# A change to a kernel

A Trainium2 kernel in Tile for eight cores. Each change is traced through the code before it is run; then its result is given, and at the end why.

## The inputs

From the reference program:

~~~python
D_MODEL = 1024
BATCH = 1
SEQ = 1024
DEPTH = 2
BLOCK_Q = 128
EPS = 1e-6
MLA_HEADS = 6
MLA_Q_LORA = 384
MLA_KV_LORA = 256
MLA_NOPE = 64
MLA_ROPE = 32
MLA_V = 64
ROPE_THETA = 10000.0
DSA_HEADS = 5
DSA_DIM = 64
IDX_HEADS = 8
IDX_DIM = 64
DSA_TOPK = 256
SB_HEADS = 5
SB_DIM = 64
REL_BUCKETS = 32
REL_MAX_DIST = 128
D_FF = -(-8 * D_MODEL // (3 * 256)) * 256
PLE_DIM = 256
MIX_WIDTH = MLA_HEADS * MLA_V + DSA_HEADS * DSA_DIM + SB_HEADS * SB_DIM
IN_SPLITS = (MLA_Q_LORA, MLA_KV_LORA, MLA_ROPE,
             DSA_HEADS * DSA_DIM, DSA_DIM, DSA_DIM,
             IDX_HEADS * IDX_DIM, IDX_DIM, IDX_HEADS,
             SB_HEADS * SB_DIM, SB_HEADS * SB_DIM, SB_HEADS * SB_DIM)
D_IN = sum(IN_SPLITS)
kernel_name = "hybrid_mla_dsa_stickbreak_trunk"
_drawn_inputs = setup_float32
def setup_float32(seed: int = 0) -> dict:
    key = jax.random.key(0)
    ks = jax.random.split(key, 18)
    f32 = jnp.float32
    nrm = lambda k, shape, scale: jax.random.normal(k, shape, f32) * scale
    gain = lambda k, shape: 1.0 + 0.05 * jax.random.normal(k, shape, f32)
    return {
        "x": nrm(ks[0], (BATCH, SEQ, D_MODEL), 1.0),
        "p": nrm(ks[1], (DEPTH, BATCH, SEQ, PLE_DIM), 1.0),
        "w_in": nrm(ks[2], (DEPTH, D_MODEL, D_IN), D_MODEL ** -0.5),
        "attn_norm": gain(ks[3], (DEPTH, D_MODEL)),
        "mla_q_norm": gain(ks[4], (DEPTH, MLA_Q_LORA)),
        "mla_w_uq": nrm(ks[5], (DEPTH, MLA_Q_LORA, MLA_HEADS * (MLA_NOPE + MLA_ROPE)), MLA_Q_LORA ** -0.5),
        "mla_kv_norm": gain(ks[6], (DEPTH, MLA_KV_LORA)),
        "mla_w_ukv": nrm(ks[7], (DEPTH, MLA_KV_LORA, MLA_HEADS * (MLA_NOPE + MLA_V)), MLA_KV_LORA ** -0.5),
        "rel_bias": nrm(ks[8], (REL_BUCKETS, DSA_HEADS), 0.5),
        "w_o": nrm(ks[9], (DEPTH, MIX_WIDTH, D_MODEL), MIX_WIDTH ** -0.5),
        "ffn_norm": gain(ks[10], (DEPTH, D_MODEL)),
        "w_gate": nrm(ks[11], (DEPTH, D_MODEL, D_FF), D_MODEL ** -0.5),
        "w_up": nrm(ks[12], (DEPTH, D_MODEL, D_FF), D_MODEL ** -0.5),
        "w_down": nrm(ks[13], (DEPTH, D_FF, D_MODEL), D_FF ** -0.5),
        "ple_norm": gain(ks[14], (DEPTH, D_MODEL)),
        "w_ple_gate": nrm(ks[15], (DEPTH, D_MODEL, D_MODEL), D_MODEL ** -0.5),
        "w_ple_proj": nrm(ks[16], (DEPTH, PLE_DIM, D_MODEL), PLE_DIM ** -0.5),
        "final_norm": gain(ks[17], (D_MODEL,)),
    }
def setup_float32(seed=0):
    import zlib
    import numpy as np
    out = dict(_drawn_inputs(seed))
    spreads = {}
    factors = {'mla_q_norm': 8.0, 'mla_kv_norm': 6.962, 'ple_norm': 5.027}
    for name, (base, spread) in spreads.items():
        noise = np.random.default_rng([zlib.crc32(name.encode()), seed]).standard_normal(out[name].shape)
        drawn = base * np.exp(spread * noise) if base else spread * noise
        out[name] = __import__('jax').numpy.asarray(drawn.astype(out[name].dtype))
    for name, factor in factors.items():
        out[name] = (out[name] * factor).astype(out[name].dtype)
    return out
def setup_inputs():
    return {k: jnp.asarray(v).astype(jnp.bfloat16) for k, v in setup_float32(0).items()}
~~~

## The kernel

This version passes the check below.

~~~python
import math
import numpy as np
import ml_dtypes
from concourse import bass, mybir
from concourse.libnrt import PhysicalAddress
from concourse.replica_groups import get_dma_mask_from_physical, logical_to_physical_core_id
BF = mybir.dt.bfloat16
F16 = mybir.dt.float16
F32 = mybir.dt.float32
AF = mybir.ActivationFunctionType
ALU = mybir.AluOpType
AX = mybir.AxisListType
NEG = -30000.0
EPS = 1e-6
TOPK = 256
NIT = 13
NR = 17
GROUPS = [list(range(8))]
def send_mask(logical, node):
    root = logical_to_physical_core_id(logical - logical % 8, node)
    return root, get_dma_mask_from_physical(logical_to_physical_core_id(logical, node), root)
REG = {}
for _half, _js in ((0, (0, 2, 4)), (1, (1, 3, 5, 6, 7))):
    _o = 0
    for _j in _js:
        REG[_j] = (_half, _o, 16 * (8 - _j))
        _o += 16 * (8 - _j)
WIN_CHUNKS = (
    (928, 1184), (1632, 1704), (1120, 1376), (1376, 1632), (2024, 2280), (2280, 2536), (416, 672), (256, 512),
    (0, 256), "ukv", (2536, 2664), "uq", (1704, 1960), (1960, 2024), (672, 928),
)
def input_shard_spec():
    return {}
def _constants():
    l = np.arange(128)
    pos = np.stack([128 * (l // 16) + 16 * c + l % 16 for c in range(8)])
    k = np.arange(1024)
    cm = np.where(k[None, None, :] <= pos[:, :, None], 0.0, -NEG).astype(np.float16)
    kk = np.arange(128)
    r = np.arange(16)
    ok = np.stack([kk[:, None] < 16 * c + r[None, :] for c in range(8)])
    sm = np.concatenate([np.where(ok, 0.0, NEG), ok], axis=2).astype(np.float16)
    half = 16
    inv = 10000.0 ** (-np.arange(half, dtype=np.float32) / half)
    ang = pos[:, :, None].astype(np.float32) * inv.astype(np.float32)
    cos, sin = np.cos(ang), np.sin(ang)
    rope = np.concatenate([cos, cos, -sin, sin], axis=-1).astype(np.float32)
    d = np.maximum(1135 - np.arange(2160), 0)
    df = np.maximum(d, 1).astype(np.float32)
    large = 16 + (np.log(df / np.float32(16)) / np.float32(math.log(8.0)) * np.float32(16)).astype(np.int32)
    bucket = np.where(d < 16, d, np.minimum(large, 31))
    onehot = (bucket[None, :] == np.arange(32)[:, None]).astype(ml_dtypes.bfloat16)
    ident = np.eye(128, dtype=np.float16)
    ntri = -(kk[:, None] >= kk[None, :]).astype(np.float16)
    nones = -np.ones((128, 128), np.float16)
    misc = np.concatenate([ident, ntri, nones], axis=1)
    return cm, sm, rope, onehot, misc
def kernel(tc, ins, outs):
    nc = tc.nc
    cm_np, sm_np, rope_np, onehot_np, misc_np = _constants()
    cm_d = nc.inline_tensor(cm_np, name="c_mask")
    sm_d = nc.inline_tensor(sm_np, name="s_mask")
    rope_d = nc.inline_tensor(rope_np, name="rope_t")
    oh_d = nc.inline_tensor(onehot_np, name="onehot_t")
    misc_d = nc.inline_tensor(misc_np, name="misc_t")
    bias_d = nc.dram_tensor("bias_scratch", [16 * 5 * 2064 + 64], F16)
    pid = nc.sync.partition_id()
    from contextlib import ExitStack, contextmanager
    with ExitStack() as es:
        const = es.enter_context(tc.sbuf_pool(name="const", bufs=1))
        ring = es.enter_context(tc.sbuf_pool(name="ring", bufs=NR))
        big = es.enter_context(tc.sbuf_pool(name="big", bufs=1))
        act = es.enter_context(tc.sbuf_pool(name="act", bufs=1))
        work = es.enter_context(tc.sbuf_pool(name="work", bufs=2))
        ps = {}
        @contextmanager
        def psum_phase(name, **bufs):
            with ExitStack() as st_:
                ps.clear()
                for tag, n in bufs.items():
                    ps[tag] = st_.enter_context(tc.psum_pool(name="ps%s_%s" % (name, tag), bufs=n))
                yield
        def S():
            return ps["S"].tile([128, 2, 512], F32, name="S")
        def T(dt=F16):
            return ps["T"].tile([128, 1024], dt, name="T")
        def TF():
            return ps["T"].tile([128, 512], F32, name="T")
        def R():
            return ps["R"].tile([128, 512], F32, name="R")
        def O():
            return ps["O"].tile([128, 512], F32, name="O")
        def O2():
            return ps["Q"].tile([128, 2, 512], F32, name="Q")
        def flat(t):
            return t[:].rearrange("p a b -> p (a b)")
        def core_rows(ap):
            return ap.rearrange("(j c r) d -> c j r d", j=8, c=8)[bass.ds(pid, 1)].rearrange("c j r d -> (c j) r d")
        wst = {}
        def wtile():
            return ring.tile([128, 2048], BF, name="w")
        xb = work.tile([128, 1024], BF, name="xb", tag="jk")
        nc.sync.dma_start(out=xb[:], in_=core_rows(ins["x"][0]))
        misc = const.tile([128, 384], F16, name="misc")
        nc.sync.dma_start(out=misc[:], in_=misc_d[:, :])
        ident, ntri, nones = misc[:, 0:128], misc[:, 128:256], misc[:, 256:384]
        gA = const.tile([128, 1024], BF, name="gA")
        def load_gA(i):
            nc.sync.dma_start(out=gA[:], in_=ins["attn_norm"][i].rearrange("(o d) -> o d", o=1).to_broadcast([128, 1024]))
        load_gA(0)
        gC = const.tile([128, 640], BF, name="gC")
        def load_gC(i):
            nc.sync.dma_start(out=gC[:, 0:384], in_=ins["mla_q_norm"][i].rearrange("(o d) -> o d", o=1).to_broadcast([128, 384]))
            nc.sync.dma_start(out=gC[:, 384:640], in_=ins["mla_kv_norm"][i].rearrange("(o d) -> o d", o=1).to_broadcast([128, 256]))
        def load_win(i, t, chunks, get):
            w = ins["w_in"][i].rearrange("(k p) f -> p k f", p=128)
            for c in chunks:
                if c == "ukv":
                    t[c] = get()[:, 0:1536].rearrange("p (k f) -> p k f", k=2)
                    nc.sync.dma_start(out=t[c], in_=ins["mla_w_ukv"][i].rearrange("(k p) f -> p k f", p=128))
                elif c == "uq":
                    t[c] = get()[:, 0:1728].rearrange("p (k f) -> p k f", k=3)
                    nc.sync.dma_start(out=t[c], in_=ins["mla_w_uq"][i].rearrange("(k p) f -> p k f", p=128))
                else:
                    a, b = c
                    v = get()[:, 0 : 8 * (b - a)].rearrange("p (k f) -> p k f", k=8)
                    nc.sync.dma_start(out=v, in_=w[:, :, a:b])
                    t[c] = v
            return t
        def wcols(win, a, m):
            for c, v in win.items():
                if isinstance(c, tuple) and c[0] <= a and a + m <= c[1]:
                    return v[:, :, a - c[0] : a - c[0] + m]
            raise KeyError((a, m))
        win = load_win(0, {}, WIN_CHUNKS[:8], wtile)
        rope = const.tile([128, 64], F32, name="rope")
        nc.scalar.dma_start(out=rope[:], in_=rope_d[:, :, :][bass.ds(nc.scalar.partition_id(), 1)].rearrange("c p f -> (c p) f"))
        cmask = const.tile([128, 1024], F16, name="cmask")
        smask = const.tile([128, 32], F16, name="smask")
        rb = const.tile([32, 5], BF, name="rb")
        p_t = const.tile([128, 2, 256], BF, name="p_t")
        g_rows = const.tile([48, 128], BF, name="g_rows")
        def load_consts():
            nc.sync.dma_start(out=cmask[:], in_=cm_d[:, :, :][bass.ds(pid, 1)].rearrange("c p f -> (c p) f"))
            nc.sync.dma_start(out=smask[:], in_=sm_d[:, :, :][bass.ds(pid, 1)].rearrange("c p f -> (c p) f"))
            oh = wtile()[0:32, :]
            nc.sync.dma_start(out=oh, in_=oh_d[:, :][:, bass.ds(112 - pid * 16, 2048)])
            nc.sync.dma_start(out=rb[:], in_=ins["rel_bias"][:, :])
            for i in range(2):
                nc.sync.dma_start(out=p_t[:, i, :], in_=core_rows(ins["p"][i, 0]))
            for nm, o in (("ffn_norm", 0), ("ple_norm", 32)):
                nc.sync.dma_start(out=g_rows[o : o + 16, :], in_=ins[nm][:, :].rearrange("i (k p) -> (i k) p", p=128))
            wst["oh"] = oh
        identb = const.tile([128, 128], BF, name="identb")
        nc.vector.tensor_copy(identb[:], ident)
        h = const.tile([128, 1024], F32, name="h")
        wz = const.tile([128, 512], BF, name="wz")
        nc.gpsimd.memset(wz[:], 0.0)
        def warm(out, n):
            for _ in range(n):
                nc.tensor.matmul(out, lhsT=wz[:, 0:128], rhs=wz[:], start=True, stop=True)
        half_neg = const.tile([128, 2], F32, name="half_neg")
        nc.gpsimd.memset(half_neg[:], -0.5)
        ones32 = const.tile([128, 128], F32, name="ones32")
        nc.gpsimd.memset(ones32[:], 1.0)
        gT = const.tile([128, 48], F32, name="gT")
        sp = big.tile([128, 5, 2, 288], F16, name="sp")
        RT = big.tile([128, 5, 2, 288], F16, name="RT")
        mineV1 = act.tile([128, 384], F16, name="mineV1")
        mineV2 = act.tile([128, 384], F16, name="mineV2")
        dqP = const.tile([128, 5, 128], F16, name="dqP")
        sqP = const.tile([128, 5, 128], F16, name="sqP")
        qT = const.tile([128, 2, 768], F16, name="qT")
        kM = big.tile([128, 8, 6, 128], F16, name="kM")
        cmin = const.tile([128, 1024], F16, name="cmin")
        bias = const.tile([128, 5, 1024], F16, name="bias")
        pT = const.tile([128, 2, 2, 128], BF, name="pT")
        pw = const.tile([128, NIT, 2], F32, name="pw")
        def setup_mid():
            for t in range(NIT):
                w = 0.47 * 0.5 ** (t + 1)
                nc.gpsimd.memset(pw[:, t, 0:1], -w if t < NIT - 1 else -2.0 * w)
                nc.gpsimd.memset(pw[:, t, 1:2], w if t < NIT - 1 else 0.0)
            for t in (dqP, sqP):
                nc.gpsimd.memset(t[:], 0.0)
            nc.gpsimd.memset(qT[96:128], 0.0)
            nc.vector.memset(kM[96:128], 0.0)
        def setup_bias():
            v_sb = ring.tile([128, 2048], F16, name="w")[0:5, :]
            for q in range(4):
                o = 512 * q
                b = R()
                nc.tensor.matmul(b[0:5, :], lhsT=rb[:, :], rhs=wst["oh"][:, o : o + 512], start=True, stop=True)
                if q % 2:
                    nc.vector.tensor_scalar(v_sb[:, o : o + 512], b[0:5, :], -1.0, None, op0=ALU.mult)
                else:
                    nc.scalar.activation(v_sb[:, o : o + 512], b[0:5, :], AF.Copy, scale=-1.0)
            base = bias_d[:]
            dst = bass.AP(tensor=base.tensor, offset=0, ap=[[2064, 5], [5 * 2064 + 1, 16], [1, 2048]])
            nc.sync.dma_start(out=dst, in_=v_sb.unsqueeze(1).to_broadcast([5, 16, 2048]))
            for j in range(8):
                src = bass.AP(tensor=base.tensor, offset=1023 - 128 * j, ap=[[5 * 2064, 16], [2064, 5], [1, 1024]])
                nc.sync.dma_start(out=bias[16 * j : 16 * j + 16, :, :], in_=src)
        def setup_late():
            tp = T(BF)
            for o in (0, 32):
                nc.tensor.transpose(tp[:, o : o + 16], g_rows[o : o + 16, :], identb[o : o + 16, o : o + 16])
                nc.vector.tensor_copy(gT[:, o : o + 16], tp[:, o : o + 16])
            for i in range(2):
                for k in range(2):
                    nc.tensor.transpose(tp[:, 128 + 256 * i + 128 * k : 256 + 256 * i + 128 * k], p_t[:, i, 128 * k : 128 * k + 128], identb[:])
            nc.vector.tensor_copy(pT[:].rearrange("p i a b -> p (i a b)"), tp[:, 128:640])
        def rstd_of(ms, n=1, extra=None, post=1.0):
            a = work.tile([128, 2], F32, name="rs_a")
            b = work.tile([128, 2], F32, name="rs_b")
            nc.vector.tensor_scalar(a[:, 0:n], ms, EPS if extra is None else extra, 0.0 if extra is None else EPS, op0=ALU.add, op1=ALU.add)
            if post != 1.0:
                nc.vector.tensor_scalar(a[:, 0:n], a[:, 0:n], post, None, op0=ALU.mult)
            nc.gpsimd.tensor_tensor(b[:, 0:n], a[:, 0:n], half_neg[:, 0:n], op=ALU.pow)
            return b
        def square_half(src, n):
            f = slice(512 * n, 512 * n + 512)
            if n == 0:
                wst["sq"] = work.tile([128, 1024], F16, name="junk", tag="jk"), work.tile([128, 2], F32, name="ms")
            junk, ms = wst["sq"]
            nc.scalar.activation(junk[:, f], src[:, f], AF.Square, scale=1.0 / 32.0, accum_out=ms[:, n : n + 1])
        def row_rstd(post=1.0, src=h, squared=False):
            if not squared:
                for n in range(2):
                    square_half(src, n)
            ms = wst["sq"][1]
            return rstd_of(ms[:, 0:1], 1, ms[:, 1:2], post)
        def gain_T(goff, add):
            hT = act.tile([128, 8, 128], F16, name="hT", tag="hT", bufs=2)
            hn = work.tile([128, 1024], F16, name="hn", tag="jk")
            for n in range(2):
                f = slice(512 * n, 512 * n + 512)
                nc.vector.tensor_tensor(h[:, f], h[:, f], add[n], op=ALU.add)
                nc.scalar.activation(hn[:, f], h[:, f], AF.Copy)
            for n in range(2):
                tp = T()
                for k in range(4):
                    nc.tensor.transpose(tp[:, 128 * k : 128 * k + 128], hn[:, 512 * n + 128 * k : 512 * n + 128 * k + 128], ident)
                nc.vector.tensor_tensor(hT[:, 4 * n : 4 * n + 4, :], tp[:, 0:512].rearrange("p (k t) -> p k t", k=4), gT[:, goff + 4 * n : goff + 4 * n + 4].unsqueeze(2).to_broadcast([128, 4, 128]), op=ALU.mult)
            return hT
        def norm_T_split(i):
            src = xb if i == 0 else h
            rs = row_rstd(1.0, src, i == 1)
            hg = work.tile([128, 1024], F32, name="hg", tag="rcd", bufs=1) if i == 0 else wst["hg"]
            hi = work.tile([128, 1024], F16, name="hi", tag="jk")
            lo = work.tile([128, 1024], F16, name="lo", tag="jk")
            if i == 0:
                for n in range(2):
                    f = slice(512 * n, 512 * n + 512)
                    nc.vector.tensor_tensor(hg[:, f], src[:, f], gA[:, f], op=ALU.mult)
                warm(O()[:], 18)
            nc.vector.tensor_scalar(hi[:, 0:512], hg[:, 0:512], rs[:, 0:1], None, op0=ALU.mult)
            nc.scalar.activation(hi[:, 512:1024], hg[:, 512:1024], AF.Copy, scale=rs[:, 0:1])
            hT = act.tile([128, 8, 128], F16, name="hT", tag="hT", bufs=2)
            hTl = act.tile([128, 8, 128], F16, name="hTl", tag="hT", bufs=2)
            def tr(src, dst, first):
                for n in range(2):
                    tp = T()
                    for k in range(4):
                        nc.tensor.transpose(tp[:, 128 * k : 128 * k + 128], src[:, 512 * n + 128 * k : 512 * n + 128 * k + 128], ident)
                    tv = tp[:, 0:512].rearrange("p (k t) -> p k t", k=4)
                    if n == 0 and first:
                        nc.vector.tensor_copy(dst[:, 0:4, :], tv)
                    else:
                        nc.scalar.activation(dst[:, 4 * n : 4 * n + 4, :], tv, AF.Copy)
            tr(hi, hT, True)
            for n in range(2):
                f = slice(512 * n, 512 * n + 512)
                nc.vector.scalar_tensor_tensor(lo[:, f], hg[:, f], rs[:, 0:1], hi[:, f], op0=ALU.mult, op1=ALU.subtract)
            if i == 0:
                nc.gpsimd.tensor_copy(h[:], xb[:])
                nc.gpsimd.memset(RT[:], 0.0)
            return hT, hTl, lambda: tr(lo, hTl, False)
        def layer(i, win):
            ENG = mybir.EngineType
            with tc.manual_schedule(engines={ENG.PE, ENG.DVE, ENG.Activation, ENG.Pool}), ExitStack() as phase:
                wst["phase"] = phase
                phase.enter_context(psum_phase("a%d" % i, R=4, T=2, O=2))
                if i == 0:
                    setup_mid()
                hT, hTl, lo_part = norm_T_split(i)
                def projT(out, a, m):
                    wv = wcols(win, a, m)
                    for k in range(8):
                        nc.tensor.matmul(out, lhsT=wv[:, k, :], rhs=hT[:, k, :], start=(k == 0), stop=(k == 7))
                def evac(dst, src, heads, scale):
                    for s in range(2):
                        d = dst[64 * s : 64 * s + 64, s:heads:2, :]
                        v = src[64 * s : 64 * s + 64, 0 : 128 * len(range(s, heads, 2))].rearrange("p (h l) -> p h l", l=128)
                        nc.scalar.activation(d, v, AF.Copy, scale=scale)
                def keys4(ap, n):
                    return ap.rearrange("p c (j r) -> p j c r", j=8)[:, 4 * n : 4 * n + 4]
                kI = big.tile([128, 8, 2, 128], F16, name="kI")
                kS = big.tile([128, 8, 3, 128], F16, name="kS")
                v1 = big.tile([128, 8, 384], F16, name="v1")
                vM = big.tile([128, 8, 384], F16, name="vM")
                mineK = act.tile([128, 5, 128], F16, name="mineK")
                mineKT = act.tile([96, 6, 128], F16, name="mineKT")
                with tc.collective(replica_groups=GROUPS, shared_outs=[kI[:], kS[:], v1[:], kM[0:96], vM[:]], sems=5) as cc:
                    attention(i, win, hT, hTl, lo_part, projT, evac, keys4, kI, kS, v1, vM, mineK, mineKT, cc)
            with tc.manual_schedule(engines={ENG.PE, ENG.DVE, ENG.Activation}), psum_phase("f%d" % i, R=4, T=2, Q=1):
                return ffn(i)
        def attention(i, win, hT, hTl, lo_part, projT, evac, keys4, kI, kS, v1, vM, mineK, mineKT, cc):
            s_kI, s_kM, s_vM, s_kS, s_v1 = cc.sems
            psk = TF()
            projT(psk[0:64, 0:128], 1632, 64)
            projT(psk[0:64, 128:256], 992, 64)
            nc.vector.tensor_copy(flat(mineK[0:64, 0:2, :]), psk[0:64, 0:256])
            nc.scalar.activation(flat(mineK[64:128, 0:2, :]), psk[0:64, 0:256], AF.Copy)
            n_kI = cc.remote_dma_broadcast_einops(kI[:], mineK[:, 0:2, :], remote_sem=s_kI, repeat="R p h l -> S p R h l")
            def held():
                w = wtile()
                nc.gpsimd.tensor_copy(w[0:1, 0:1], mineK[0:1, 0, 0:1])
                return w
            if i == 0:
                load_gC(0)
            load_win(i, win, WIN_CHUNKS[8:12], held)
            if i == 0:
                nc.gpsimd.tensor_copy(cmask[0:1, 0:1], mineK[0:1, 0, 0:1])
                load_consts()
            load_win(i, win, WIN_CHUNKS[12:], held)
            iqT = act.tile([128, 4, 128], F16, name="iqT")
            psi = O()
            for t in range(4):
                projT(psi[:, 128 * t : 128 * t + 128], 1120 + 128 * t, 128)
            nc.scalar.activation(flat(iqT), psi[:], AF.Copy)
            lo_part()
            psk = TF()
            for t in range(3):
                projT(psk[:, 128 * t : 128 * t + 128], 2024 + 128 * t, 128)
            nc.scalar.activation(flat(mineK[:, 2:5, :]), psk[:, 0:384], AF.Copy)
            cc.wait_inc(s_kI, n_kI, acquire=[kI[:]])
            ps1 = [TF(), TF()]
            def c_proj(n, o, a, m, ks=16):
                wv = wcols(win, a, m)
                for k in range(ks):
                    nc.tensor.matmul(ps1[n][:, o : o + m], lhsT=(hT if k < 8 else hTl)[:, k % 8, :], rhs=wv[:, k % 8, :], start=(k == 0), stop=(k == ks - 1))
            c_proj(1, 288, 1696, 8, 8)
            iw = work.tile([128, 8], F32, name="iw")
            nc.vector.tensor_scalar(iw[:], ps1[1][:, 288:296], 8.0 ** -0.5 * 0.125, None, op0=ALU.mult)
            diagw = work.tile([128, 8, 128], F16, name="diagw", bufs=1)
            for t in range(8):
                nc.vector.tensor_scalar(diagw[:, t, :], ident, iw[:, t : t + 1], None, op0=ALU.mult)
            c_proj(1, 128, 512, 160)
            c_proj(1, 0, 384, 128)
            if i == 0:
                warm(ps1[0][:], 3)
            junk = work.tile([128, 1024], F16, name="junk", tag="jk")
            ms = work.tile([128, 2], F32, name="ms")
            nc.scalar.activation(junk[:, 384:640], ps1[1][:, 0:256], AF.Square, scale=1.0 / 16.0, accum_out=ms[:, 1:2])
            rs_kv = rstd_of(ms[:, 1:2])
            ms2 = work.tile([128, 2], F32, name="ms")
            isc_ps = [O(), O()]
            rels = {}
            def idx_score(t):
                n, hp = t // 4, t % 4
                pr = [R(), R()]
                rel = rels[t] = [work.tile([128, 512], F16, name="rel0", tag="P", bufs=3), work.tile([128, 512], F16, name="rel1", tag="bsel", bufs=2)]
                for s in range(2):
                    lo = 64 * s
                    nc.tensor.matmul(pr[s][:], lhsT=iqT[lo : lo + 64, hp, :], rhs=keys4(kI[lo : lo + 64, :, 0, :], n), start=True, stop=True)
                nc.scalar.activation(rel[0][:], pr[0][:], AF.Relu)
                nc.vector.tensor_scalar(rel[1][:], pr[1][:], 0.0, None, op0=ALU.max)
            def idx_sum(t):
                n, hp = t // 4, t % 4
                for s in range(2):
                    nc.tensor.matmul(isc_ps[n][:], lhsT=diagw[:, 2 * hp + s, :], rhs=rels[t][s][:], start=(hp == 0 and s == 0), stop=(hp == 3 and s == 1))
            cn = work.tile([128, 640], F32, name="cn", tag="rcd", bufs=1)
            ch = work.tile([128, 2, 640], F16, name="ch", bufs=1)
            cT = work.tile([128, 2, 640], F16, name="cT", bufs=1)
            kr = work.tile([128, 3, 32], F32, name="kr", bufs=1)
            qk = work.tile([128, 18, 96], F16, name="qk", bufs=1)
            def c_norm(ps, f, m, r):
                nc.vector.scalar_tensor_tensor(cn[:, f], ps[:, 0:m], r, gC[:, f], op0=ALU.mult, op1=ALU.mult)
                nc.scalar.activation(ch[:, 0, f], cn[:, f], AF.Copy)
            def c_low(f):
                nc.vector.tensor_tensor(ch[:, 1, f], cn[:, f], ch[:, 0, f], op=ALU.subtract)
            def c_tr(o, m, eng):
                tp = T()
                for u in range(2):
                    for k in range(m // 128):
                        nc.tensor.transpose(tp[:, m * u + 128 * k : m * u + 128 * k + 128], ch[:, u, o + 128 * k : o + 128 * k + 128], ident)
                d = cT[:, :, o : o + m]
                v = tp[:, 0 : 2 * m].rearrange("p (u f) -> p u f", u=2)
                if eng == 0:
                    nc.vector.tensor_copy(d, v)
                else:
                    nc.scalar.activation(d, v, AF.Copy)
            KV, Q = slice(384, 640), slice(0, 384)
            def k_rope():
                krp = ps1[1][:, 256:288]
                nc.vector.tensor_tensor(kr[:, 0, :], krp, rope[:, 0:32], op=ALU.mult)
                nc.vector.tensor_tensor(kr[:, 1, 0:16], krp[:, 16:32], rope[:, 32:48], op=ALU.mult)
                nc.vector.tensor_tensor(kr[:, 1, 16:32], krp[:, 0:16], rope[:, 48:64], op=ALU.mult)
                nc.vector.tensor_tensor(kr[:, 2, :], kr[:, 0, :], kr[:, 1, :], op=ALU.add)
                nc.vector.tensor_copy(qk[:, 0:6, 64:96], kr[:, 2:3, :].to_broadcast([128, 6, 32]))
            def ukv(n):
                pskv = TF()
                for u in range(2):
                    for k in range(2):
                        nc.tensor.matmul(pskv[:, 0:384], lhsT=cT[:, u, 384 + 128 * k : 512 + 128 * k], rhs=win["ukv"][:, k, 384 * n : 384 * n + 384], start=(u == 0 and k == 0), stop=(u == 1 and k == 1))
                pkv = pskv[:, 0:384].rearrange("p (h e) -> p h e", h=3)
                nc.scalar.activation(qk[:, 3 * n : 3 * n + 3, 0:64], pkv[:, :, 0:64], AF.Copy)
                nc.scalar.activation(mineV2[:, 192 * n : 192 * n + 192].rearrange("p (h e) -> p h e", h=3), pkv[:, :, 64:128], AF.Copy)
            def k_tr():
                tp = T()
                for t in range(6):
                    nc.tensor.transpose(tp[0:96, 128 * t : 128 * t + 128], qk[:, t, :], ident)
                nc.scalar.activation(flat(mineKT), tp[0:96, 0:768], AF.Copy)
            isc = act.tile([128, 1024], F16, name="isc")
            st = act.tile([128, 8], F32, name="st")
            selm = act.tile([128, 1024], F16, name="selm")
            mid, cnt, below, above, am, inv, am2 = (st[:, u : u + 1] for u in range(7))
            ab = work.tile([128, 1024], F16, name="junk", tag="jk")
            def half_max(n, out):
                f = slice(512 * n, 512 * n + 512)
                nc.scalar.activation(ab[:, f], isc_ps[n][:], AF.Abs)
                nc.vector.tensor_scalar(ab[:, f], ab[:, f], 0.0, 0.0, op0=ALU.add, op1=ALU.max, accum_out=out)
            pend_steps = list(range(NIT))
            def step():
                if not pend_steps:
                    return
                t = pend_steps.pop(0)
                jk = work.tile([128, 1024], F16, name="junk", tag="jk")
                nc.vector.tensor_scalar(jk[:], isc[:], mid, 0.5 - TOPK, op0=ALU.is_ge, op1=ALU.add, accum_out=cnt)
                nc.vector.tensor_scalar(st[:, 2:4], pw[:, t, :], mid, None, op0=ALU.add)
                nc.vector.tensor_scalar(mid, cnt, below, above, op0=ALU.max, op1=ALU.min)
            def proj_v():
                psv = R()
                for o, a, n in ((0, 1056, 64), (64, 2344, 192), (256, 2536, 128)):
                    wv = wcols(win, a, n)
                    for k in range(8):
                        nc.tensor.matmul(psv[:, o : o + n], lhsT=hT[:, k, :], rhs=wv[:, k, :], start=(k == 0), stop=(k == 7))
                nc.scalar.activation(mineV1[:], psv[:, 0:384], AF.Copy)
            def after(t):
                nonlocal rs_q, n_kS
                if t == -1:
                    c_norm(ps1[1], KV, 256, rs_kv[:, 0:1])
                    k_rope()
                    if i == 0:
                        warm(ps1[0][:], 4)
                    c_proj(0, 0, 0, 256)
                elif t == 0:
                    c_low(KV)
                    c_proj(0, 256, 256, 128)
                    nc.scalar.activation(junk[:, 0:384], ps1[0][:, 0:384], AF.Square, scale=384.0 ** -0.5, accum_out=ms2[:, 0:1])
                elif t == 1:
                    c_tr(384, 256, 0)
                    rs_q = rstd_of(ms2[:, 0:1])
                    n_kS = cc.remote_dma_broadcast_einops(kS[:], mineK[:, 2:5, :], remote_sem=s_kS, repeat="R p h l -> S p R h l")
                elif t == 2:
                    c_norm(ps1[0], Q, 384, rs_q[:, 0:1])
                    ukv(0)
                elif t == 3:
                    half_max(0, am)
                    c_low(Q)
                    ukv(1)
                elif t == 4:
                    k_tr()
                elif t == 5:
                    if i == 0:
                        setup_bias()
                elif t == 6:
                    if i == 0:
                        setup_late()
                    c_tr(0, 384, 1)
                    if i == 0:
                        nc.gpsimd.tensor_scalar(cmin[:], cmask[:], -1.495 / 30000.0, 1.0, op0=ALU.mult, op1=ALU.add)
            rs_q = n_kS = None
            idx_score(0)
            idx_score(1)
            after(-1)
            for t in range(8):
                if t + 2 < 8:
                    idx_score(t + 2)
                idx_sum(t)
                after(t)
            n_kM = cc.remote_dma_broadcast_einops(kM[0:96], mineKT[:], remote_sem=s_kM, repeat="R p h l -> S p R h l")
            n_vM = cc.remote_dma_broadcast_einops(vM[:], mineV2[:], remote_sem=s_vM, repeat="R (j r) f -> S (R r) j f", sizes=dict(j=8, r=16))
            half_max(1, am2)
            nc.scalar.activation(junk[0:1, 0:1], half_neg[0:1, 0:1], AF.Softplus)
            nc.vector.tensor_tensor(am, am, am2, op=ALU.max)
            nc.vector.tensor_scalar(inv, am, 1.0 / 0.45, 1e-30, op0=ALU.mult, op1=ALU.max)
            nc.vector.reciprocal(inv, inv)
            nc.vector.memset(mid, 0.0)
            for n in range(2):
                f = slice(512 * n, 512 * n + 512)
                nc.vector.scalar_tensor_tensor(isc[:, f], isc_ps[n][:], inv, cmin[:, f], op0=ALU.mult, op1=ALU.min)
            proj_v()
            n_v1 = cc.remote_dma_broadcast_einops(v1[:], mineV1[:], remote_sem=s_v1, repeat="R (j r) f -> S (R r) j f", sizes=dict(j=8, r=16))
            cc.wait_inc(s_kS, n_kS, acquire=[kS[:]])
            skl = big.tile([128, 3, 8, 128], F16, name="skl")
            for t in range(3):
                nc.gpsimd.tensor_copy(skl[:, t].rearrange("p j (c r) -> p j c r", c=8), kS[:, :, t, :].rearrange("p c (j r) -> p j c r", j=8))
            def zmm(z, hd, b):
                for j in range(8):
                    if REG[j][0] == b:
                        _, o, w = REG[j]
                        nc.tensor.matmul(z[:, o : o + w], lhsT=skl[:, hd // 2, j, :], rhs=sqP[:, hd, 16 * j : 128], start=(o == 0), stop=True, skip_group_check=True)
            def sb_first(hd):
                z = S()
                for b in range(2):
                    zmm(z[:, b, :], hd, b)
                nc.scalar.activation(sp[:, hd], z[:, :, 0:288], AF.Softplus)
            def sb_second(hd, b):
                z = TF()
                zmm(z, hd, b)
                for j in range(8):
                    if REG[j][0] == b:
                        o = REG[j][1]
                        nc.tensor.matmul(z[:, o : o + 16], lhsT=ident, rhs=smask[:, 0:16], start=False, stop=True, skip_group_check=True)
                nc.tensor.matmul(z[:, 0:288], lhsT=ntri, rhs=sp[:, hd, b, :], start=False, stop=True, skip_group_check=True)
                nc.tensor.matmul(z[:, 0:288], lhsT=nones, rhs=RT[:, hd, b, :], start=False, stop=True, skip_group_check=True)
                nc.scalar.activation(sp[:, hd, b], z[:, 0:288], AF.Exp)
            def sb_pv(hd, out):
                for j in range(8):
                    b, o, w = REG[j]
                    nc.tensor.matmul(out[64:128, 16 * j : 128], lhsT=v1[:, j, 64 + 64 * hd : 128 + 64 * hd], rhs=sp[:, hd, b, o : o + w], start=(j == 0), stop=(j == 7))
            q32 = work.tile([128, 6, 96], F32, name="q32", tag="rcd", bufs=1)
            for n in range(2):
                psq = R()
                for u in range(2):
                    for k in range(3):
                        nc.tensor.matmul(psq[:, 0:288], lhsT=cT[:, u, 128 * k : 128 * k + 128], rhs=win["uq"][:, k, 288 * n : 288 * n + 288], start=(u == 0 and k == 0), stop=(u == 1 and k == 2))
                nc.scalar.activation(q32[:, 3 * n : 3 * n + 3, :], psq[:, 0:288].rearrange("p (h e) -> p h e", h=3), AF.Copy, scale=-(96.0 ** -0.5))
            step()
            rt = work.tile([128, 2, 6, 32], F32, name="rt", bufs=1)
            qr = q32[:, :, 64:96]
            nc.vector.tensor_tensor(rt[:, 0], qr, rope[:, 0:32].unsqueeze(1).to_broadcast([128, 6, 32]), op=ALU.mult)
            nc.vector.tensor_tensor(rt[:, 1, :, 0:16], qr[:, :, 16:32], rope[:, 32:48].unsqueeze(1).to_broadcast([128, 6, 16]), op=ALU.mult)
            nc.vector.tensor_tensor(rt[:, 1, :, 16:32], qr[:, :, 0:16], rope[:, 48:64].unsqueeze(1).to_broadcast([128, 6, 16]), op=ALU.mult)
            nc.vector.tensor_tensor(qr, rt[:, 0], rt[:, 1], op=ALU.add)
            step()
            psi = R()
            for t in range(2):
                projT(psi[:, 128 * t : 128 * t + 128], 1704 + 128 * t, 128)
            projT(psi[0:64, 256:384], 1960, 64)
            nc.scalar.activation(flat(qk[:, 6:12, :]), flat(q32), AF.Copy)
            nc.gpsimd.tensor_tensor(flat(qk[:, 12:18, :]), flat(q32), flat(qk[:, 6:12, :]), op=ALU.subtract)
            evac(sqP, psi, 5, 0.125)
            def gated():
                w = wtile()
                nc.gpsimd.tensor_copy(w[0:1, 0:1], kS[0:1, 0, 0, 0:1])
                return w
            wod = ins["w_o"][i]
            wo = {}
            for t0 in (0, 2, 4, 6):
                v = gated()[:, :].rearrange("p (t d) -> p t d", t=2)
                for t in (t0, t0 + 1):
                    wo[t] = v[:, t - t0, :]
                    if t < 3:
                        nc.sync.dma_start(out=wo[t], in_=wod[128 * t : 128 * t + 128, :])
                    else:
                        a = 384 + 64 * (t - 3)
                        nc.sync.dma_start(out=wo[t][0:64], in_=wod[a : a + 64, :])
                        nc.sync.dma_start(out=wo[t][64:128], in_=wod[a + 320 : a + 384, :])
            wst["ffn_w"] = [load_ffn(i, fb, gated) for fb in range(2)]
            cc.wait_inc(s_kM, n_kM, acquire=[kM[0:96]])
            cc.wait_inc(s_vM, n_vM, acquire=[vM[:]])
            cc.wait_inc(s_v1, n_v1, acquire=[v1[:]])
            wst["ffn_w"] += [load_ffn(i, fb, gated) for fb in range(2, 4)]
            step()
            pse = R()
            for t in range(3):
                projT(pse[:, 128 * t : 128 * t + 128], 672 + 128 * t, 128)
            evac(dqP, pse, 5, -0.125)
            wst["phase"].close()
            wst["phase"].enter_context(psum_phase("b%d" % i, S=2, T=3, O=1))
            sb_first(0)
            sb_first(1)
            step()
            step()
            sb_first(2)
            for u in range(2):
                tp = T()
                for t in range(6):
                    nc.tensor.transpose(tp[0:96, 128 * t : 128 * t + 128], qk[:, 6 + 6 * u + t, :], ident)
                nc.scalar.activation(qT[0:96, u, :], tp[0:96, 0:768], AF.Copy)
                step()
                sb_first(3 + u)
            step()
            for j in range(8):
                b, o, w = REG[j]
                nc.gpsimd.tensor_tensor(sp[:, :, b, o : o + 16], sp[:, :, b, o : o + 16], smask[:, 16:32].unsqueeze(1).to_broadcast([128, 5, 16]), op=ALU.mult)
            for j in range(7, 0, -1):
                b, o, w = REG[j]
                bp, op_, wp_ = REG[j - 1]
                nc.gpsimd.tensor_tensor(RT[:, :, bp, op_ + 16 : op_ + 16 + w], sp[:, :, b, o : o + w], RT[:, :, b, o : o + w], op=ALU.add)
            mixT = act.tile([128, 8, 128], F16, name="mixT")
            mo = [O(), None]
            class Head:
                def __init__(self, score, mask, v_of, o_ap):
                    self.score_, self.mask, self.v_of, self.o_ap = score, mask, v_of, o_ap
                def score(self):
                    self.sc = S()
                    self.score_(self.sc)
                def soft(self):
                    m = self.m = work.tile([128, 4], F32, name="mx", bufs=4)
                    scf = flat(self.sc)
                    nc.vector.tensor_tensor_reduce(scf, scf, self.mask(), 1.0, 3.0e38, op0=ALU.add, op1=ALU.min, accum_out=m[:, 0:1])
                    self.P = work.tile([128, 1024], F16, name="P", tag="P", bufs=3)
                    nc.scalar.activation(self.P[:], scf, AF.Exp, bias=m[:, 0:1], scale=-1.0, accum_out=m[:, 2:3])
                def diag(self):
                    nc.vector.reciprocal(self.m[:, 3:4], self.m[:, 2:3])
                    self.dg = work.tile([128, 128], F16, name="dg", bufs=2)
                    nc.vector.tensor_scalar(self.dg[:], ident, self.m[:, 3:4], None, op0=ALU.mult)
                def trans(self, b):
                    if b == 0:
                        self.pt = work.tile([128, 2, 288], F16, name="pt", bufs=3)
                    tp = TF()
                    for j in range(8):
                        if REG[j][0] == b:
                            _, o, w = REG[j]
                            nc.tensor.matmul(tp[:, o : o + w], lhsT=self.P[:, 128 * j : 128 * j + 128], rhs=self.dg[:, 16 * j : 128], start=True, stop=True)
                    nc.scalar.activation(self.pt[:, b], tp[:, 0:288], AF.Copy)
                def pv(self):
                    o_ap = self.o_ap()
                    for j in range(8):
                        b, o, w = REG[j]
                        nc.tensor.matmul(o_ap[:, 16 * j : 128], lhsT=self.v_of(j), rhs=self.pt[:, b, o : o + w], start=(j == 0), stop=(j == 7))
            def mla(hd):
                def score(sc):
                    for n in range(2):
                        for u in range(2):
                            nc.tensor.matmul(sc[:, n, :], lhsT=qT[:, u, 128 * hd : 128 * hd + 128], rhs=keys4(kM[:, :, hd, :], n), start=(u == 0), stop=(u == 1))
                lo = 64 * (hd % 2)
                col = 128 * (hd // 2)
                return Head(score, lambda: cmask[:], lambda j: vM[:, j, 64 * hd : 64 * hd + 64], lambda: mo[0][lo : lo + 64, col : col + 128])
            late = []
            bsel = {}
            POOL_BIAS = (1, 2, 3)
            def dsa(hd):
                def score(sc):
                    for n in range(2):
                        nc.tensor.matmul(sc[:, n, :], lhsT=dqP[:, hd, :], rhs=keys4(kI[:, :, 1, :], n), start=True, stop=hd in POOL_BIAS)
                        if hd not in POOL_BIAS:
                            nc.tensor.matmul(sc[:, n, :], lhsT=ident, rhs=bias[:, hd, 512 * n : 512 * n + 512], start=False, stop=True)
                def o_ap():
                    if hd < 4:
                        return mo[1][0:64, 128 * hd : 128 * hd + 128]
                    late.append(TF())
                    return late[0][0:64, 0:128]
                return Head(score, lambda: (bsel[hd] if hd in POOL_BIAS else selm)[:], lambda j: v1[:, j, 0:64], o_ap)
            def bias_sel(hd):
                bsel[hd] = work.tile([128, 1024], F16, name="bsel", tag="bsel", bufs=2)
                nc.gpsimd.tensor_tensor(bsel[hd][:], bias[:, hd, :], selm[:], op=ALU.add)
            po = []
            def w_out(ts, n):
                for t in ts:
                    nc.tensor.matmul(po[n], lhsT=mixT[:, t, :], rhs=wo[t][:, 512 * n : 512 * n + 512], start=(t == 0), stop=(t == 7))
            heads = [mla(hd) for hd in range(6)] + [dsa(hd) for hd in range(5)]
            nh = len(heads)
            sb_units = [(hd, b) for hd in (4, 0, 1, 2, 3) for b in range(2)]
            sb_of = {2: (0, 1), 3: (2, 3), 4: (4,), 5: (5, 6), 6: (7,), 7: (8,), 8: (9,)}
            heads[0].score()
            for t in range(nh + 1):
                if t + 1 < nh:
                    heads[t + 1].score()
                if t < nh:
                    heads[t].soft()
                if t >= 1:
                    heads[t - 1].diag()
                if t == 8:
                    bias_sel(3)
                step()
                if not pend_steps and not bsel:
                    nc.vector.tensor_scalar(selm[:], isc[:], mid, -NEG, op0=ALU.is_lt, op1=ALU.mult)
                    bias_sel(1)
                    bias_sel(2)
                if t == nh:
                    break
                if t == 10:
                    heads[8].pv()
                    nc.vector.tensor_copy(flat(mixT[:, 3:6, :]), mo[1][:, 0:384])
                if t >= 1:
                    heads[t - 1].trans(0)
                    heads[t - 1].trans(1)
                if t == 10:
                    po.append(S()[:, 0, :])
                    w_out(range(0, 3), 1)
                for u in sb_of.get(t, ()):
                    sb_second(*sb_units[u])
                if 2 <= t < 10:
                    heads[t - 2].pv()
                if t == 5:
                    sb_pv(4, mo[0][:, 384:512])
                if t == 7:
                    nc.scalar.activation(flat(mixT[:, 0:3, :]), mo[0][:, 0:384], AF.Copy)
                    nc.scalar.activation(mixT[64:128, 7, :], mo[0][64:128, 384:512], AF.Copy)
                    mo[1] = O()
                if 8 <= t < 10:
                    for hd in {8: (0, 1), 9: (2, 3)}[t]:
                        sb_pv(hd, mo[1][:, 128 * hd : 128 * hd + 128])
                if t == 9:
                    po.append(TF()[:])
                    w_out(range(0, 3), 0)
            w_out(range(3, 6), 0)
            heads[10].trans(0)
            heads[10].trans(1)
            heads[9].pv()
            nc.scalar.activation(mixT[:, 6, :], mo[1][:, 384:512], AF.Copy)
            w_out(range(3, 6), 1)
            heads[10].pv()
            nc.vector.tensor_copy(mixT[0:64, 7, :], late[0][0:64, 0:128])
            w_out((6,), 0)
            w_out((6,), 1)
            w_out((7,), 0)
            w_out((7,), 1)
            idle = O()[:]
            warm(idle, 4)
            wst["hf"] = gain_T(8 * i, po)
            warm(idle, 3)
            wst["rs"] = row_rstd()
        def load_ffn(i, fb, get):
            wg, wu = (get()[:, :].rearrange("p (k f) -> p k f", k=8) for _ in range(2))
            wd = get()[:, :].rearrange("p (k f) -> p k f", k=2)
            f0 = 256 * fb
            nc.sync.dma_start(out=wg, in_=ins["w_gate"][i].rearrange("(k p) f -> p k f", p=128)[:, :, f0 : f0 + 256])
            nc.sync.dma_start(out=wu, in_=ins["w_up"][i].rearrange("(k p) f -> p k f", p=128)[:, :, f0 : f0 + 256])
            nc.sync.dma_start(out=wd, in_=ins["w_down"][i][f0 : f0 + 256, :].rearrange("(k p) d -> p k d", p=128))
            return wg, wu, wd
        def ffn(i):
            hf = wst["hf"]
            pd = O2()
            pend = None
            rs = wst["rs"]
            rsd = work.tile([128, 128], F32, name="rsd", bufs=1)
            nc.vector.tensor_scalar(rsd[:], ident, rs[:, 0:1], None, op0=ALU.mult)
            rsB = work.tile([128, 128], F32, name="rsB", bufs=1)
            def down(fb, aT, wd):
                for m in range(2):
                    for n in range(2):
                        nc.tensor.matmul(pd[:, n, :], lhsT=aT[:, m, :], rhs=wd[:, m, 512 * n : 512 * n + 512], start=(fb == 0 and m == 0), stop=(fb == 10 and m == 1))
            ffn_w = wst["ffn_w"]
            for fb in range(11):
                wg, wu, wd = ffn_w[fb] if fb < len(ffn_w) else load_ffn(i, fb, wtile)
                gu = TF()
                for b, w in ((0, wg), (1, wu)):
                    for m in range(2):
                        o = 256 * b + 128 * m
                        for k in range(8):
                            nc.tensor.matmul(gu[:, o : o + 128], lhsT=w[:, k, 128 * m : 128 * m + 128], rhs=hf[:, k, :], start=(k == 0), stop=(k == 7))
                if fb == 0:
                    rbp = R()
                    nc.tensor.matmul(rbp[:, 0:128], lhsT=ones32[:], rhs=rsd[:], start=True, stop=True)
                    nc.vector.tensor_copy(rsB[:], rbp[:, 0:128])
                gs = work.tile([128, 4, 128], F16, name="gs", tag="gs")
                nc.vector.tensor_tensor(gs[:], gu[:].rearrange("p (b t) -> p b t", b=4), rsB[:].unsqueeze(1).to_broadcast([128, 4, 128]), op=ALU.mult)
                sl = work.tile([128, 256], F16, name="sl")
                nc.scalar.activation(sl[:], flat(gs[:, 0:2]), AF.Silu)
                aT = work.tile([128, 2, 128], F16, name="aT", bufs=3)
                nc.vector.tensor_tensor(flat(aT), flat(gs[:, 2:4]), sl[:], op=ALU.mult)
                if pend:
                    down(*pend)
                pend = (fb, aT, wd)
            wpp = wtile()[:, :].rearrange("p (k f) -> p k f", k=2)
            nc.sync.dma_start(out=wpp, in_=ins["w_ple_proj"][i].rearrange("(k p) d -> p k d", p=128))
            wpg = []
            for n in range(4):
                v = wtile()[:, :].rearrange("p (k f) -> p k f", k=2)
                nc.sync.dma_start(out=v, in_=ins["w_ple_gate"][i][256 * n : 256 * n + 256, :].rearrange("(k p) d -> p k d", p=128))
                wpg += [v[:, 0, :], v[:, 1, :]]
            if i == 0:
                nc.vector.tensor_copy(gA[0:1, 0:1], h[0:1, 0:1])
                load_gA(1)
                load_gC(1)
            nwin = load_win(1, {}, WIN_CHUNKS[:8], wtile) if i == 0 else None
            if i == 0:
                gfin, hg = gA, work.tile([128, 1024], F32, name="hg", tag="rcd", bufs=1)
                wst["hg"] = hg
            else:
                gfin, hg = ring.tile([128, 1024], BF, name="w"), ring.tile([128, 1024], F32, name="w")
                nc.sync.dma_start(out=gfin[:], in_=ins["final_norm"][:].rearrange("(o d) -> o d", o=1).to_broadcast([128, 1024]))
                wst["fin"] = hg, [ring.tile([128, 2, 1024], BF, name="w") for _ in range(4)]
                for e in wst["fin"][1]:
                    nc.gpsimd.memset(e[:], 0.0)
            down(*pend)
            pu, pg = [R(), R()], [R(), R()]
            for n in range(2):
                for k in range(2):
                    nc.tensor.matmul(pu[n][:], lhsT=pT[:, i, k, :], rhs=wpp[:, k, 512 * n : 512 * n + 512], start=(k == 0), stop=(k == 1))
            hp_ = gain_T(32 + 8 * i, [pd[:, 0, :], pd[:, 1, :]])
            rs2 = row_rstd(4.0)
            pgs = [pg[0], pg[1], TF(), TF()]
            th = [work.tile([128, 256], F32, name="th", tag="gs") for _ in range(2)]
            for q in range(4):
                f = slice(256 * q, 256 * q + 256)
                pq, t_ = pgs[q][:, 0:256], th[q % 2]
                for k in range(8):
                    nc.tensor.matmul(pq, lhsT=hp_[:, k, :], rhs=wpg[k][:, f], start=(k == 0), stop=(k == 7))
                nc.scalar.activation(t_[:], pq, AF.Tanh, scale=rs2[:, 0:1])
                nc.vector.scalar_tensor_tensor(t_[:], t_[:], 1.0, pu[q // 2][:, 256 * (q % 2) : 256 * (q % 2) + 256], op0=ALU.add, op1=ALU.mult)
                nc.vector.scalar_tensor_tensor(h[:, f], t_[:], 0.5, h[:, f], op0=ALU.mult, op1=ALU.add)
                (nc.gpsimd if q < 3 else nc.vector).tensor_tensor(hg[:, f], h[:, f], gfin[:, f], op=ALU.mult)
                if q % 2:
                    square_half(h, q // 2)
            if i == 0:
                warm(pd[:, 0, :], 14)
            return nwin
        win = layer(0, win)
        layer(1, win)
        hg, every = wst["fin"]
        rs = row_rstd(squared=True)
        ob = act.tile([128, 1024], BF, name="ob", tag="hT", bufs=2)
        for n in range(4):
            f = slice(256 * n, 256 * n + 256)
            if n % 2:
                nc.scalar.activation(ob[:, f], hg[:, f], AF.Copy, scale=rs[:, 0:1])
            else:
                nc.vector.tensor_scalar(ob[:, f], hg[:, f], rs[:, 0:1], None, op0=ALU.mult)
        with tc.collective(replica_groups=GROUPS, shared_outs=[e[:] for e in every], sems=7) as cc:
            for arm in tc.SwitchCoreId([mybir.EngineType.Pool]):
                node, rank = arm.node_id_4, arm.logical % 8
                if rank:
                    root, mask = send_mask(arm.logical, node)
                    to = PhysicalAddress.from_phys(root, node_id=node)
                    cc.remote_dma(every[rank // 2][:, rank % 2, :], ob[:], remote_sem=cc.sems[rank - 1], pid=to.pnc, routing_id=to.rid, dma_engine_mask=mask)
                else:
                    cc.wait_entry_barrier(synchronizes=[e[:] for e in every])
                    for r in range(1, 8):
                        inc = bin(send_mask(arm.logical + r, node)[1]).count("1")
                        cc.wait_inc(cc.sems[r - 1], inc, acquire=[every[r // 2][:, r % 2, :]])
        ov = outs[0][0].rearrange("(j R r) d -> j r R d", j=8, R=8)
        nc.sync.dma_start(out=ov[:, :, 0, :], in_=ob[:])
        for R in (1, 2, 3, 4, 5, 6, 7):
            (nc.scalar if R % 2 else nc.sync).dma_start(out=ov[:, :, R, :], in_=every[R // 2][:, R % 2, :])
~~~

## The check

Each version is built for the chip and then run in the instruction-level simulator with its race detector on. The run must end, and the outputs must be finite and agree with the reference within bounds. A version can fail by a data race, a semaphore race, a deadlock, NaN or inf, wrong values, a read of memory that it has not written, or a refusal by the build. The simulator fills memory that was never written with NaN and refuses most reads of bytes that still belong to an earlier tile. Tile gives a tile its slot at its first write; tiles of one tag take their slots in the order in which the code first writes them, while other ready work may be reordered; a deadlock over slots is found when the kernel is built.

## Change 1, to the kernel above

~~~diff
--- before.py
+++ after.py
@@ -205,7 +205,9 @@
             tp = T(BF)
             for o in (0, 32):
                 nc.tensor.transpose(tp[:, o : o + 16], g_rows[o : o + 16, :], identb[o : o + 16, o : o + 16])
+            for o in (0, 32):
                 nc.vector.tensor_copy(gT[:, o : o + 16], tp[:, o : o + 16])
+            tp = T(BF)
             for i in range(2):
                 for k in range(2):
                     nc.tensor.transpose(tp[:, 128 + 256 * i + 128 * k : 256 + 256 * i + 128 * k], p_t[:, i, 128 * k : 128 * k + 128], identb[:])
~~~

### Trace

1. The diff has one hunk, in `setup_late`. It splits the loop over `o in (0, 32)` in two, so both g_rows transposes into `tp` come first and both copies into `gT` follow. It then adds a second `tp = T(BF)`, so the four `p_t` transposes and the unchanged final copy `nc.vector.tensor_copy(pT[...], tp[:, 128:640])` use a new tile. Touched: pool `ps["T"]` (tag T, bufs=2 in phase a), PSUM banks of that tag, `gT`, `pT`. No semaphore, DMA or shape changes.

2. Sizes. `T(BF)` is [128, 1024] in bf16, 2048 bytes per partition, one bank. Phase "a" opens `R=4, T=2, O=2`: 4 + 2 + 2 = 8 banks, all of PSUM. `bufs` is unchanged, so no space is added; the second tile is one more rotation through the two T slots.

3. Does the first tile keep its data until both copies are done? Trip o=0 writes `tp[:, 0:16]` from `g_rows[0:16, :]`, a [16,128] input with identity `identb[0:16, 0:16]`. Trip o=32 writes `tp[:, 32:48]` from `g_rows[32:48]` with `identb[32:48, 32:48]`. The copies then read columns 0:16 and 32:48. The PSUM page of the Trainium skill says a 2-byte transpose writes pairs as 4-byte words; 16 is even and bytes 0 and 64 are 4-aligned, so each element lands in place. It also says such a transpose clears the bank's bits and overwrites, never accumulates, so the second transpose does not harm the data of the first. Columns 16:32 remain unwritten, and nothing reads them: the copies name exactly the two written ranges, and `gT` is read at `goff` 0, 8, 32, 40 with width 8, inside 0:16 and 32:48.

4. Does grouping transposes before copies open a PSUM collision? Previously copy o=0 stood between the transposes. Now PE writes twice, then DVE reads twice; the copies depend on the transposes through Tile's tracked RAW. No PE write to this tile follows the reads, since `tp` is rebound. This removes one PE/DVE alternation on that bank.

5. Second tile: who writes before the read? With i=0, k=0 the range is 128:256; i=0, k=1 gives 256:384; i=1, k=0 gives 384:512; i=1, k=1 gives 512:640. Together they cover 128:640, exactly the range the pT copy reads. That copy uses the rebound name, the same tile the transposes write. Columns 0:128 of the new tile are never read. The destination `p i a b` flattens to 2·2·128 = 512, matching 512 columns. Every pair is aligned.

6. Can the rotation deadlock with two T slots? The question is who holds T at `after(6)`. `ps1 = [TF(), TF()]` holds both T slots from its first writes. Tile order matters: ps1[1] is written by the c_proj calls, ps1[0] by c_proj(0,...) or the warm. Last readers: ps1[1] is read by c_norm KV and k_rope in `after(-1)`; ps1[0] is read by the Square in `after(0)` and `c_norm(ps1[0], Q, ...)` in `after(2)`. All precede `after(6)`.

7. T uses between: `c_tr(384, 256, 0)` at t=1 takes the slot of ps1[1], freed after k_rope. `ukv(0)` at t=2, `ukv(1)` at t=3, and `k_tr` at t=4 each have finished readers written in their own calls. At t=6, `setup_late` takes tile X then Y, and `c_tr(0, 384, 1)` takes Z. X waits for ukv(1)'s readers or k_tr's; Y waits for the other; Z reuses X's slot, released by the two gT copies. Those copies precede Z in code order and need only X's transposes. No wait points forward.

8. Manual scheduling is on for PE, DVE, Activation and Pool, so those engines follow code order. PE order is X transposes, Y transposes, Z transposes. DVE order is gT copies, pT copy. Y's transposes may wait on ACT's k_tr copy or ukv copies, issued earlier by ACT and dependent only on earlier PE work. The chain is acyclic.

9. Do the later tiles disturb phase "b"? The phase closes by `wst["phase"].close()` after these releases; the added tile's last reader, the pT copy, comes earlier in code. pT is first read in `ffn`, gT in `gain_T`. `p_t` and `g_rows` are loaded by `load_consts`, called before the loop.

10. The riskiest new access is the second tile's first write into a two-slot tag already used by earlier tiles; `nc.scalar.activation(flat(mineKT), tp[0:96, 0:768], AF.Copy)` and the ukv copies close it by ending the earlier users. No fault was found, so the forecast is a pass.

Verdict before the run: it passes the check (chance of passing: 96 in 100).

### Result

The version failed with a data race.

~~~text
concourse.bass_interp.WorkerRaceCondition: Worker process crashed during simulation: 1 (exit code 1), 2 (exit code 1), 3 (exit code 1), 4 (exit code 1), 5 (exit code 1), 6 (exit code 1), 7 (exit code 1), 8 (exit code 1)
Worker 1 raised bass_rust.PsumBankConflict: PSUM bank conflict (core 0): PE WRITE(T_652) and the earlier PE WRITE(T_652) both use PSUM bank 5, partitions 0-31, and nothing orders them: the earlier instruction is PE instruction #476 and engine PE is only synchronized with PE instructions through #462. PSUM collision: two Tensor Engine matmuls from different row tiles (stationary operands at SBUF partitions 0 and 32, tiling mode 32x128) write the same PSUM bank quadrant (partitions 0-127 and 0-127) without ordering. The PE array runs different row tiles of one tiling mode concurrently; on trn2 t [cut]
Prior Instruction I-653 :  PE Matmult out=[dt.bfloat16@T_652_set:[[1024, 128], [1, 16]]] in=[dt.bfloat16@identb_143_set:[[128, 16], [1, 16]], dt.bfloat16@g_rows_142_set:[[128, 16], [1, 128]]] start_tensor_calc=True stop_tensor_calc=True is_transpose=True tile_size=(32, 128) tile_position=(0, 0) ldweights=False  layer=timed_kernel
Current Instruction I-654 :  PE Matmult out=[dt.bfloat16@T_652_set+32:[[1024, 128], [1, 16]]] in=[dt.bfloat16@identb_143_set+4128:[[128, 16], [1, 16]], dt.bfloat16@g_rows_142_set+4096:[[128, 16], [1, 128]]] start_tensor_calc=True stop_tensor_calc=True is_transpose=True tile_size=(32, 128) tile_position=(32, 0) ldweights=False  update:S[PE_88]+=4 layer=timed_kernel
Prior Instruction Traceback:
File "kernel.py", line 807, in kernel
win = layer(0, win)
File "kernel.py", line 307, in layer
attention(i, win, hT, hTl, lo_part, projT, evac, keys4, kI, kS, v1, vM, mineK, mineKT, cc)
File "kernel.py", line 484, in attention
after(t)
~~~

## Trying a fix

The message pairs two PE writes of tile T_652 in PSUM bank 5: I-653, PE instruction #476, tile_position (0, 0), and I-654, tile_position (32, 0). PE is synchronized only through #462. They are the g_rows transposes for o=0 and o=32. Disjoint columns do not help, since both write partitions 0-127 of one bank from different row tiles. In the old loop, the o=0 copy stood between them: DVE waited for the first transpose and, through same-bank ordering, PE waited for that copy. The added second `for o in (0, 32):` moved the copy behind both writes. A repair can separate the banks or restore the wait by moving the copy back between the two writes; moving it back would undo the grouping. One T tile per row tile keeps it. `idx_score` already separates its row tiles in `pr`; `setup_bias` uses one row tile.

~~~diff
--- before.py
+++ after.py
@@ -203,9 +203,9 @@
                 nc.sync.dma_start(out=bias[16 * j : 16 * j + 16, :, :], in_=src)
         def setup_late():
-            tp = T(BF)
+            tg = {0: T(BF), 32: T(BF)}
             for o in (0, 32):
-                nc.tensor.transpose(tp[:, o : o + 16], g_rows[o : o + 16, :], identb[o : o + 16, o : o + 16])
+                nc.tensor.transpose(tg[o][:, o : o + 16], g_rows[o : o + 16, :], identb[o : o + 16, o : o + 16])
             for o in (0, 32):
-                nc.vector.tensor_copy(gT[:, o : o + 16], tp[:, o : o + 16])
+                nc.vector.tensor_copy(gT[:, o : o + 16], tg[o][:, o : o + 16])
             tp = T(BF)
             for i in range(2):
~~~

The two tiles are live together, so the row-tile 0 and 32 writes use different banks. PSUM stays at 8 banks. The new risk is three T tiles over two slots: the p_t tile waits for the o=0 copy and the following `c_tr` tile for the o=32 copy. Both copies precede those writes in code and need only earlier transposes, so no cycle forms. A hidden second fault seems unlikely. Chance of passing: 95 in 100.

The patched version passed the check.

The run confirms that the patched version passes the check; it was not run on a chip. The patch cures the fault: the two gain transposes stay grouped, but in separate banks. It gives up some of the overlap that the added `tp` allowed, since with two T slots that tile takes the o=0 tile's slot and its first transpose waits for the o=0 copy.

## Why change 1 failed

The PSUM page of the Trainium skill says that different row tiles of one tiling mode may not write one bank quadrant at the same time. Within one tile, Tile gives two TensorE instructions queue order only. What protected these lines before the change was the VectorE read between the two writes.

A chip would be exposed too: the skill reports two such TensorE writes measured as error 1004 at 4 or more fp32 columns, silently wrong sums at 1-2. This exact pair of bf16 transposes was not run on one.

The trace in hindsight. Step 4 went wrong. It asked only about PE against DVE and concluded "This removes one PE/DVE alternation on that bank", without asking what that alternation ordered.

Step 3 had the decisive facts, start partitions 0 and 32 with 16 rows each, but its argument went on only to element placement and accumulation bits. Its statement "the second transpose does not harm the data of the first" assumed the two writes do not overlap in time. Step 8's PE code order gives no such guarantee across row tiles. Step 10 then named the wrong access as the riskiest: it was the o=32 transpose into the first tile, not the second tile's first write. The slices `g_rows[o : o + 16, :]` with `o in (0, 32)` and one shared `tp` showed the fault before the run. The patched version gives each of the two slices its own tile in `tg`.

To carry over. When two matmuls or transposes write one quadrant of a PSUM bank with no wait or explicit drain between them, as after an edit that removes or moves the read between them, compare the start partitions of their SBUF operands: if they fall in different row tiles of one tiling mode, queue order is not enough, and either a wait or an explicit drain must separate the two writes or they must not share a bank quadrant, for which a bank each is the simple way.
